# A change to a kernel

A Trainium2 kernel in raw Bass. Each change is traced through the code before it is run; then its result is given, and at the end why.

## The inputs

From the reference program:

~~~python
D_MODEL = 1024
BATCH = 1
SEQ = 256
DEPTH = 1
MEM_LEN = 256
D_CONV = D_MODEL
CONV_KERNEL = 31
D_SHORT = D_MODEL
SHORT_KERNEL = 3
D_POOL = D_MODEL
POOL_WINDOWS = (2, 4, 8, 16)
N_POOL_GROUPS = 4
POOL_GROUP = D_POOL // N_POOL_GROUPS
N_BRANCHES = 3
D_IN_PROJ = 2 * D_CONV + 3 * D_SHORT + D_POOL + N_BRANCHES * D_MODEL
N_XHEADS = 4
XHEAD_DIM = D_MODEL // N_XHEADS
N_EXPERTS = 32
TOP_K = 4
D_EXPERT = D_MODEL
SWIGLU_LIMIT = 7.0
SWIGLU_ALPHA = 1.702
EXPERT_BLOCK = 128
DEEPNORM_ALPHA = float((2 * DEPTH) ** 0.25)
DEEPNORM_BETA = float((8 * DEPTH) ** -0.25)
LN_EPS = 1e-5
DEPTH_2 = 2
HEAD_DIM = 64
N_SB_HEADS = 8
N_MOBA_HEADS = 8
N_ATT_HEADS = N_SB_HEADS + N_MOBA_HEADS
ATT_W = N_ATT_HEADS * HEAD_DIM
SB_QBLOCK = 128
MOBA_BLOCK = 256
MOBA_TOPK = 3
MOBA_QBLOCK = 32
N_RET_HEADS = 4
RET_DK = D_MODEL // N_RET_HEADS
RET_DV = 2 * RET_DK
RET_QK_W = N_RET_HEADS * RET_DK
RET_V_W = N_RET_HEADS * RET_DV
RET_CHUNK = 128
D_FF = -(-8 * D_MODEL // 768) * 256
def setup_inputs(seed=0):
    out = dict(first_inputs(seed))
    for name, value in second_inputs(seed + 1).items():
        if name != "x":
            out[name + "_2"] = value
    return out
def setup_inputs(seed=0):
    import zlib
    import numpy as np
    out = dict(_drawn_inputs(seed))
    spreads = {}
    factors = {'mem_ln_g': 4.962,
     'mem_ln_b': 2.891,
     'ln_a_b': 4.214,
     'b_a_out': 3.791,
     'b_gu': 8.0,
     'b_down': 8.0,
     'ret_gn_2': 2.883}
    for name, (base, spread) in spreads.items():
        noise = np.random.default_rng([zlib.crc32(name.encode()), seed]).standard_normal(out[name].shape)
        drawn = base * np.exp(spread * noise) if base else spread * noise
        out[name] = __import__('jax').numpy.asarray(drawn.astype(out[name].dtype))
    for name, factor in factors.items():
        out[name] = (out[name] * factor).astype(out[name].dtype)
    return out
~~~

## The kernel

This version passes the check below. Parts that the changes do not touch are left out, as marked.

~~~python
from contextlib import ExitStack
import concourse.bass as bass
import numpy as np
from concourse import mybir
F32 = mybir.dt.float32
F32R = mybir.dt.float32r
I32 = mybir.dt.int32
U32 = mybir.dt.uint32
ALU = mybir.AluOpType
ACT = mybir.ActivationFunctionType
AX_X = mybir.AxisListType.X
P = 128
D = 1024
T = 256
DC = D // P
TT = T // P
# ... lines 17 to 21 left out
BANKS = 4
TAPS_A, TAPS_B = 31, 3
# ... lines 24 to 26 left out
NEXP, TOPK = 32, 4
CAP = 64
# ... lines 29 to 32 left out
LN_EPS, RMS_EPS, GN_EPS = 1e-5, 1e-6, 1e-5
# ... lines 34 to 42 stand in the diff
PARAMS = [("b_in", 72), ("conv_a_w", TAPS_A * DC), ("conv_b_w", TAPS_B * DC), ("mem_ln_g", DC), ("mem_ln_b", DC),
          ("conv_a_b", DC), ("ln_a_g", DC), ("ln_a_b", DC), ("b_a_out", DC), ("pool_scale", DC), ("ln1_g", DC),
          ("ln1_b", DC), ("ln2_g", DC), ("ln2_b", DC), ("c_2", DC),
          ("norm_gains_2", 4 * DC), ("ret_gn_2", 16), ("ada_b_2", 96), ("b_gu", NEXP * 16)]
# ... lines 47 to 66 left out
        self.freed = []
# ... lines 68 to 71 left out
class Plan:
    def __init__(self):
        self.tiles = []
        self.units = []
# ... lines 76 to 97 left out
        b.units = []
# ... lines 99 to 126 left out
    def turn(self):
        b = Block()
        b.groups = [self.groups + q for q in range(4)]
        self.groups += 4
        for g in b.groups:
            self.products += 1
            self.done[g] = self.products
        return b
def build_program(nc, a, consts1, consts2, decay, params, rows, out):
    with ExitStack() as ctx:
        def sb(name, shape, dt=F32):
            return ctx.enter_context(nc.sbuf_tensor(name, shape, dt))
        sems = {}
        def sem(name):
            if name not in sems:
                sems[name] = ctx.enter_context(nc.semaphore(name))
            return sems[name]
        bank = [ctx.enter_context(nc.psum_tensor(f"bank{i}", [P, 512], F32)) for i in range(4)]
        pair = [ctx.enter_context(nc.psum_tensor(f"pair{i}", [P, 1024], F32)) for i in range(2)]
# ... lines 146 to 167 left out
        ones_at = sb("ones_at", [P, 32 + ADA_SUMS - 1])
# ... lines 169 to 178 left out
        def split_big(i, chunks=DC, at=0):
# ... lines 180 to 185 left out
        ident = k1("ident")
# ... lines 187 to 207 left out
        ada = []
        def ada_tiles(n):
# ... lines 210 to 219 stand in the diff
            branch_gate[name, i] = plan.block([(w_in, O_G + off + 512 * i, 512)])
# ... lines 221 to 229 left out
        pool_tile.freed = [("mm_done", plan.products)]
# ... lines 231 to 263 left out
        N1, PRODUCTS1, UNITS1 = len(plan.tiles), plan.products, len(plan.units)
        plan.shift = 2
        qkv_w, ret_w = a["att_w_qkv_2"][0], a["ret_w_in_2"][0]
        turn_h = [plan.turn()]
        aq, ak, av = [], [], []
# ... lines 269 to 277 stand in the diff
        ak.append(plan.block([(qkv_w, D + 512, 512)]))
        a_outs = plan_groups(1)
        rope_groups = plan_groups(2)
        a_outs += plan_groups(1)
# ... lines 282 to 288 stand in the diff
        gate_up, down = [], []
        def plan_feed_forward(layer):
            w = a["ffn_w_gate_up_2"][layer]
            turn_h.append(plan.turn())
# ... lines 293 to 319 left out
        evac = [sem(f"evacuated{i}") for i in range(BANKS)]
# ... lines 321 to 389 left out
        h_tok, acc = tokens(8), tokens(2)
# ... lines 391 to 395 left out
        actT = cut(e0 + 3584, 512).rearrange("p (c j) -> p c j", c=DC)
        last_actT = cut(e0, 512).rearrange("p (c j) -> p c j", c=DC)
        y_s, GT = cut(e0 + 4096, 512), cut(e0 + 4608, 256)
# ... lines 399 to 402 left out
        gateT = cut(r0 + 512, 256)
        bdown = cv_pad[:, :, :].rearrange("p c t -> p (c t)")[:, RH * T:RH * T + D]
# ... lines 405 to 415 left out
        nrounds = sb("nrounds", [P, 2], I32)
# ... lines 417 to 427 left out
        stats = small[:, 0:24].rearrange("p (i b s) -> p i b s", i=TT, b=2)
        moments = small[:, 24:28].rearrange("p (i m) -> p i m", i=TT)
        inv, warm = small[:, 30:32], small[:, 63:64]
        NSB = 8
        attn2, q2, kk2 = big(1), big(3), big(4)
# ... lines 433 to 444 left out
        rot_t = [cut(DC * T + 1024 * i, 1024).rearrange("p (h t) -> p h t", h=RH) for i in range(2)]
# ... lines 446 to 452 stand in the diff
        def ada_cols(s):
            n = len(ADA_SETS[s])
            return ada_bank[s][:, 0:4 * n].rearrange("p (q i) -> p q i", q=4)
        def mod_cols(s):
            i = ADA_SETS[s]
# ... lines 458 to 471 left out
        def split(name, src, high, low, turned=False):
# ... lines 473 to 488 left out
        s_h = [split("h0", big(6), x_high[:, :, :], x_low[:, :, :], True)]
# ... lines 490 to 495 left out
        def units_of(*blocks):
            return [u.n for b in blocks for u in b.units]
# ... lines 498 to 517 left out
        t_h = [Turn(turn_h[k], x_tok, scol(k), mcol(k // 2, 3 * (k % 2)), big(6), inv_diag) for k in range(4)]
# ... lines 519 to 635 left out
        def _(pe):
            def open_group(g):
                if g >= BANKS:
                    pe.wait_ge(evac[g % BANKS], g // BANKS)
                return bank[g % BANKS]
# ... lines 641 to 645 left out
            def feature(b, x, units=(0, 1, 2, 3, 4, 5), turned=None):
                for u in [b.units[i] for i in units if i < len(b.units)]:
                    g = b.groups[u.j]
                    acc_bank = open_group(g) if u.k0 == 0 else bank[g % BANKS]
                    pe.wait_ge(sem("w_low" if u.n else "first_low"), u.n + 1)
                    high, low = high_part(u), low_part(u)
                    if turned and u is b.units[0]:
                        first, pieces = splits[turned][0:2]
                        m = list(TURNED).index(turned)
                        for ch in range(2):
                            for k in range(u.kc):
                                if ch == 0 and k == 0:
                                    pe.wait_ge(sem("x_high"), first + 2)
                                if ch == 0:
                                    pe.wait_ge(sem(("turned_high_a", "turned_high_v")[k // 4]), 4 * m + k % 4 + 1)
                                for n, w in enumerate((high, low)):
                                    pe.matmul(acc_bank[:, ch * T:(ch + 1) * T], w[:, k, ch * P:(ch + 1) * P], x[0][:, k, :],
                                              start=k + n + ch == 0, stop=False, skip_group_check=True)
                        for k in range(u.kc):
                            if k % 4 == 0:
                                pe.wait_ge(sem("x_split"), first + 3 + k // 4)
                            for ch in range(2):
                                mm = pe.matmul(acc_bank[:, ch * T:(ch + 1) * T], high[:, k, ch * P:(ch + 1) * P],
                                               x[1][:, k, :], start=False, stop=k == b.kc - 1, skip_group_check=True)
                        mm.then_inc(sem("mm_done"), 1)
                        continue
                    for ch in range(2):
                        for k in range(u.kc):
                            kk = u.k0 + k
                            if u.n == 0 and ch == 0 and k == 4:
                                pe.wait_ge(sem("w_low"), 1)
                            if ch == 0 and u.j == 0 and kk == b.kc // 2 and x[2]:
                                pe.wait_ge(sem("x_split"), x[2])
                            for n, (w, xs) in enumerate(((high, x[0]), (high, x[1]), (low, x[0]))):
                                mm = pe.matmul(acc_bank[:, ch * T:(ch + 1) * T], w[:, k, ch * P:(ch + 1) * P],
                                               xs[:, kk, :], start=kk + ch + n == 0, stop=kk == b.kc - 1 and n == 2,
                                               skip_group_check=True)
                    mm.then_inc(sem("mm_done"), 1)
            def token(b, x, ready=None, units=(0, 1, 2, 3, 4, 5)):
# ... lines 685 to 688 left out
                for u, i in steps:
# ... lines 690 to 694 left out
                    for k in range(u.kc):
# ... lines 696 to 698 left out
                        if i == 0 and ready is not None:
                            name, before, chunks = ready
                            pe.wait_ge(sem(name), before + kk // chunks + 1)
# ... lines 702 to 705 left out
            def turn(t, between=None):
                for i in range(TT):
                    if i and between:
                        between()
                    pe.wait_ge(sem("tok_ready"), TT * t.n + i + 1)
                    for h in range(2):
                        turned = open_group(t.block.groups[2 * i + h])
                        for k in range(4):
                            c = 4 * h + k
                            x, dst = t.src[:, i, c * P:(c + 1) * P], turned[:, k * P:(k + 1) * P]
                            if t.scale:
                                mm = pe.matmul(dst, x, t.scale[i], start=True, stop=True)
                            else:
                                mm = pe.transpose(dst, x, ident)
                        mm.then_inc(sem("mm_done"), 1)
# ... lines 721 to 725 left out
            def norm_mean(n):
                for c in range(DC):
                    mm = pe.matmul(bank[4][:, 0:T], n.mean[:, :], n.src[:, c, :], start=c == 0, stop=c == DC - 1)
                mm.then_inc(sem("ln_mean"), 1)
            def norm_var(n):
                for c in range(DC):
                    if c % (DC // 2) == 0:
# ... lines 733 to 754 stand in the diff
                pe.wait_ge(sem("ada_taken"), s + 1)
                for q in range(4):
                    mm = pe.matmul(ada_cols(s)[:, q, :], ada_acc[:, q * P:(q + 1) * P], rows4[:, 0:len(ADA_SETS[s])],
                                   start=True, stop=True)
                mm.then_inc(sem("ada_reduced"), 1)
# ... lines 760 to 883 left out
            pe.matmul(bank[2][:, 0:NEXP], ones[:, :], mask[:, 1, :], start=False, stop=True).then_inc(sem("r_totals"), 1)
# ... lines 885 to 911 left out
            def turn_halves(it):
                for b in range(2):
                    pe.wait_ge(sem("m_gus"), it * 2 + (b + 1))
                    fours = gu_s[b].rearrange("p (m j) -> p j m", j=4)
                    for c in range(4):
                        mm = pe.transpose(bank[2 + b][:, c * P:(c + 1) * P], fours[:, c, :], ident)
                    mm.then_inc(sem("m_guturn"), 1)
            def turn_gates(e, dst=bank[5]):
                pe.wait_ge(sem("m_gsel"), e + 1)
# ... lines 921 to 927 stand in the diff
                    pe.wait_ge(sem("m_act"), e * 2 + (1 + t))
# ... lines 929 to 935 stand in the diff
                s, loads_in = place(e, t)
                pe.wait_ge(sem("m_act"), e * 2 + (1 + t))
                for j in range(4):
                    if j == 0:
                        pe.wait_ge(held_loaded[s], (loads_in + 1) * 16)
                    elif t and j == 2:
# ... lines 942 to 957 stand in the diff
                pe.wait_ge(sem("m_acc"), it * 4)
# ... lines 959 to 961 left out
# ... lines 962 to 971 stand in the diff
            expert_gate_up(0, range(RING))
            ada_reduce(0)
            pe.wait_ge(sem("r_gates"), 1)
            for i in range(TT):
                mm = pe.matmul(bank[5][0:NEXP, i * P:(i + 1) * P], gates[:, i, :], ident, start=True, stop=True)
# ... lines 977 to 982 left out
# ... lines 983 to 989 stand in the diff
# ... lines 990 to 992 left out
                scatter(e)
# ... lines 994 to 997 left out
# ... lines 998 to 1024 stand in the diff
                wait_evac(pe, aq[0].groups[p // 2])
                wait_evac(pe, ak[0].groups[p // 2])
# ... lines 1027 to 1088 left out
            def soft_out(m):
# ... lines 1090 to 1093 left out
                dst = open_group(g) if m % 2 == 0 else bank[g % BANKS]
# ... lines 1095 to 1097 left out
                                    soft_t[m % 2][:, j, :])
# ... lines 1099 to 1111 stand in the diff
            sb_scores(3)
            token(av[0], s_h[0], units=(1,))
            feature(aq[1], s_h[0], units=(0,))
# ... lines 1115 to 1125 left out
            feature(ak[1], s_h[0], units=(1,))
            sb_out(2)
            sb_out(3)
            token(av[1], s_h[0], units=(0,))
# ... lines 1130 to 1150 stand in the diff
                token(b, s_attn2)
            def feed_forward(layer):
                turn(t_h[2 * layer + 1])
                for i, b in enumerate(gate_up[layer]):
                    feature(b, s_h[2 * layer + 1], turned=None if i else ("h1", "h3")[layer])
# ... lines 1156 to 1184 left out
            def ret_turned(h):
                pe.wait_ge(sem("gn_x"), h + 1)
                for q, g in enumerate(ret_turn[h]):
                    dst = open_group(g)
                    for ch in range(2):
                        for i in range(TT):
                            f = RV * h + P * (2 * q + ch)
# ... lines 1192 to 1200 stand in the diff
            token(rv[2], s_h[2])
            ret_out(0)
            token(rv[3], s_h[2], units=(0,))
            ret_out(1)
            token(rv[3], s_h[2], units=(1,))
# ... lines 1206 to 1219 left out
        def _(act):
            steps = [0]
            def link(ins):
                steps[0] += 1
                ins.then_inc(sem("act_step"), 1)
                act.wait_ge(sem("act_step"), steps[0])
            highs = [0]
            def high_until(n):
                while highs[0] <= n:
# ... lines 1229 to 1232 left out
                    nc.scalar.activation(high_part(u), raw_part(u), ACT.Copy).then_inc(sem("w_high"), 1)
                    highs[0] += 1
            def split_high(name, turned=None, which=None):
                first, pieces, src, high, _ = splits[name]
                if first:
                    act.wait_ge(sem("x_split"), first)
                for k in which or range(pieces):
                    if turned:
                        wait_evac(act, turned.groups[k])
                    nc.scalar.activation(piece(high, k, pieces), piece(src, k, pieces), ACT.Copy).then_inc(sem("x_high"), 1)
# ... lines 1243 to 1246 left out
            def group(g, op):
# ... lines 1248 to 1250 left out
                ins.then_inc(evac[g % BANKS], 1)
# ... lines 1252 to 1255 left out
            def root(i, eps_col):
                stds[0] += 1
                act.wait_ge(sem("spread"), i + 1 + spreads[0])
                nc.scalar.activation(inv[:, i:i + 1], moments[:, i, 1:2], ACT.Sqrt,
                                     bias=eps[:, eps_col:eps_col + 1]).then_inc(sem("std"), 1)
                spreads[0] += 2 * i
            spreads, adds = [0], [0]
            def sum_squares(i, o=None):
                adds[0] += 1
                act.wait_ge(sem("resid"), adds[0])
                if o is None:
                    link(nc.scalar.activation(junk, x_tok[:, i, :], ACT.Square, accum_out=sums[:, 2 + i:3 + i]))
                    return
                link(nc.scalar.activation(junk[:, 0:512], x_tok[:, i, 512 * o:512 * (o + 1)], ACT.Square,
                                          accum_out=sums[:, 2 * o + i:2 * o + i + 1]))
                if o == 0:
                    link(nc.scalar.activation(sums[:, i:i + 1], sums[:, i:i + 1], ACT.Identity, scale=1.0 / D,
                                              bias=eps[:, 1:2]))
            def rms_root(i, whole=False):
                stds[0] += 1
                nc.scalar.activation(inv[:, i:i + 1], sums[:, 2 + i:3 + i], ACT.Sqrt, scale=1.0 / D,
                                     bias=eps[:, 1:2] if whole else sums[:, i:i + 1]).then_inc(sem("std"), 1)
            def ready_roots():
                nc.scalar.activation(warm, eps[:, 0:1], ACT.Sqrt)
            def turn_out(t, i):
# ... lines 1281 to 1284 left out
                ins.then_inc(evac[g % BANKS], 1)
# ... lines 1286 to 1292 left out
            def turn_out_last(t, name):
# ... lines 1294 to 1302 left out
                ins.then_inc(evac[g % BANKS], 1)
# ... lines 1304 to 1308 left out
            def gate_row_in(n):
                for o in range(2):
                    act.wait_ge(sem("gate_mm"), 2 * n + o + 1)
                    nc.scalar.activation(gate_row[:, 512 * o:512 * (o + 1)], bank[gate_banks[n][o]][:, :],
                                         ACT.Copy).then_inc(sem("gate_row"), 1)
# ... lines 1314 to 1325 left out
            def norm_square(n, blocks=None):
                if n.c:
                    act.wait_ge(sem("ln_cen"), n.c)
                for i, c in enumerate(halves(n.src)):
                    if blocks:
                        wait_evac_all(act, blocks[i:i + 1])
                    nc.scalar.activation(n.sq[:, c, :], n.src[:, c, :], ACT.Square).then_inc(sem("ln_sq"), 1)
            def norm_std(n):
                act.wait_ge(sem("ln_var"), n.n)
                if n.n > 1:
# ... lines 1336 to 1342 stand in the diff
                if s:
                    act.wait_ge(sem("ada_reduced"), s)
                nc.scalar.activation(ada_acc, ada_bank[s][:, :], ACT.Copy).then_inc(sem("ada_taken"), 1)
            act.wait_ge(sem("consts_set"), 3)
            nc.scalar.activation(warm, eps[:, 0:1], ACT.Copy)
            first = plan.units[0]
            for k in range(2):
# ... lines 1350 to 1352 left out
                nc.scalar.activation(high_part(first)[:, 4 * k:4 * k + 4, :], raw_part(first)[:, 4 * k:4 * k + 4, :],
                                     ACT.Copy).then_inc(sem("w_high" if k else "first_high"), 1)
# ... lines 1355 to 1452 left out
            def x_in(h):
                act.wait_ge(sem("x_out"), h + 1)
                nc.scalar.activation(attn[:, 2 * h:2 * h + 2, :].rearrange("p c t -> p (c t)"), bank[h][:, :],
                                     ACT.Copy).then_inc(sem("x_oT"), 1)
# ... lines 1457 to 1484 left out
            def rows_in(it):
                act.wait_ge(sem("m_gather"), it + 1)
                nc.scalar.activation(xg_s, bank[4][:, :], ACT.Copy).then_inc(sem("m_xg"), 1)
            def inputs_in(it):
                act.wait_ge(sem("m_xturn"), it + 1)
                nc.scalar.activation(xgT.rearrange("p h c j -> p c h j"),
                                     bank[6][:, :].rearrange("p (c h j) -> p c h j", c=4, h=2),
                                     ACT.Copy).then_inc(sem("m_xgT"), 1)
            def halves_in(it):
                act.wait_ge(sem("tiles_taken"), taken(it, RING - 1) + 1)
                for b in range(2):
                    nc.scalar.activation(gu_s[b], bank[b][:, :], ACT.Copy).then_inc(sem("m_gus"), 1)
# ... lines 1497 to 1501 left out
                                         ACT.Sigmoid, scale=SWISH).then_inc(sem("m_sig"), 1)
# ... lines 1503 to 1511 stand in the diff
            act.wait_ge(sem("r_gateT"), 1)
            nc.scalar.activation(gateT[0:NEXP, :], bank[5][0:NEXP, 0:T], ACT.Copy).then_inc(sem("r_gateT_in"), 1)
# ... lines 1514 to 1519 left out
            with act.Fori(0, rest) as e:
# ... lines 1521 to 1523 left out
                gates_in(e)
# ... lines 1525 to 1547 stand in the diff
                turn_rms(t_h[2 * layer + 1], ("h1", "h3")[layer])
                for i, b in enumerate(gate_up[layer]):
# ... lines 1550 to 1554 left out
                    nc.scalar.activation(ff_s[i % 2], bank[g % BANKS][:, :], ACT.Silu).then_inc(evac[g % BANKS], 1)
# ... lines 1556 to 1558 left out
            def sb_copy(p):
                act.wait_ge(sem("a_z"), p + 1)
                nc.scalar.activation(a_z[p], heads2[p % 2], ACT.Copy, scale=HD ** -0.5).then_inc(sem("a_zs"), 1)
# ... lines 1562 to 1570 left out
            def sb_in(k):
                act.wait_ge(sem("a_o"), 2 * k + 2)
                nc.scalar.activation(attn2[:, 2 * k:2 * k + 2, :].rearrange("p c t -> p (c t)"),
                                     bank[a_outs[k] % BANKS][:, :], ACT.Copy).then_inc(evac[a_outs[k] % BANKS], 1)
# ... lines 1575 to 1583 left out
            def soft_turned(m):
# ... lines 1585 to 1587 left out
                nc.scalar.activation(soft_t[m % 2], heads2[1], ACT.Copy).then_inc(sem("b_pT"), 1)
            def soft_in(k):
                act.wait_ge(sem("b_o"), 2 * k + 2)
# ... lines 1591 to 1597 stand in the diff
            sb_copy(1)
# ... lines 1599 to 1625 left out
                wait_evac(act, g)
# ... lines 1627 to 1635 stand in the diff
            soft_in(1)
            for g in b_outs:
                wait_evac(act, g)
            split_high("attn2", which=(1,))
            high_until(units_of(ao[0])[1])
            first_squares(ao)
# ... lines 1642 to 1644 left out
            high_until(units_of(rq[0])[1])
# ... lines 1646 to 1652 stand in the diff
                                     bias=eps[:, 2:3]).then_inc(sem("gn_std"), 1)
# ... lines 1654 to 1659 left out
            def ret_silu(h, j):
                g, c = rg[h].groups[j], 4 * h + 2 * j
                complete(g)
                nc.scalar.activation(ret_g[:, c:c + 2, :].rearrange("p c t -> p (c t)"), bank[g % BANKS][:, :],
                                     ACT.Silu).then_inc(evac[g % BANKS], 1)
            def ret_high(h):
                act.wait_ge(sem("ret_gated"), h + 1)
                nc.scalar.activation(ret_split[0][:, 4 * h:4 * h + 4, :], ret_g[:, 4 * h:4 * h + 4, :],
                                     ACT.Copy).then_inc(sem("ret_high"), 1)
# ... lines 1669 to 1703 left out
        def _(dve):
            steps = [0]
            def link(ins):
                steps[0] += 1
                ins.then_inc(sem("dve_step"), 1)
                dve.wait_ge(sem("dve_step"), steps[0])
            V = nc.vector
            lows = [0]
            def low_until(n):
                while lows[0] <= n:
                    u = plan.units[lows[0]]
                    dve.wait_ge(sem("w_high"), u.n + 1)
                    V.tensor_tensor(low_part(u), raw_part(u), high_part(u).bitcast(F32), ALU.subtract).then_inc(sem("w_low"), 1)
                    lows[0] += 1
            def split_low(name, which=None):
                first, pieces, src, high, low = splits[name]
                for k in which or range(pieces):
                    dve.wait_ge(sem("x_high"), first + k + 1)
                    V.tensor_tensor(piece(low, k, pieces), piece(src, k, pieces), piece(high, k, pieces).bitcast(F32),
                                    ALU.subtract).then_inc(sem("x_split"), 1)
# ... lines 1724 to 1730 left out
            def norm_finish(n, affine=True):
# ... lines 1732 to 1734 left out
                for i, half_chunks in enumerate(halves(mid)):
                    src, m = n.src[:, half_chunks, :], mid[:, half_chunks, :]
# ... lines 1737 to 1747 left out
            def conv_until(n):
                while taps[0] < n:
                    m = taps[0]
                    pair, tap, c = m // (2 * TAPS_A), m % (2 * TAPS_A) // 2, 2 * (m // (2 * TAPS_A)) + m % 2
# ... lines 1752 to 1774 left out
            def measure(i, b, src):
                V.bn_stats(stats[:, i, b, :], src[:, i, 512 * b:512 * (b + 1)]).then_inc(sem("measured"), 1)
                measures[0] += 1
            measures = [0]
            spreads, inverses = [0], [0]
            def spread(i):
                dve.wait_ge(sem("measured"), measures[0])
# ... lines 1782 to 1792 left out
            def scale_diag(t, i):
                invert(i)
                V.tensor_scalar(t.scale[i], ident, inv[:, i:i + 1], None, ALU.mult).then_inc(sem("tok_ready"), 1)
# ... lines 1796 to 1801 left out
            def turn_out_last(t, name):
                g, parts = turned_part(t, 1, 1)
                dve.wait_ge(sem("mm_done"), plan.done[g])
                first, _, src, high, low = splits[name]
# ... lines 1806 to 1850 left out
            V.memset(ones_at[:, ADA_SUMS - 1:ADA_SUMS], 1.0).then_inc(sem("ones_at"), 1)
# ... lines 1852 to 2104 left out
            for q in range(4):
                i, f = q // 2, slice((q % 2) * 512, (q % 2 + 1) * 512)
                V.tensor_scalar(acc[:, i, f], h_tok[:, i, f], ALPHA, None, ALU.mult).then_inc(sem("m_acc"), 1)
            dve.wait_ge(sem("m_acc"), 4)
# ... lines 2109 to 2113 left out
                ins.then_inc(sem("m_gsel"), 1)
# ... lines 2115 to 2135 left out
            def accumulate(e):
                for q in range(4):
                    dve.wait_ge(sem("m_scatter"), e * 4 + (q + 1))
                    i, f = q // 2, slice((q % 2) * 512, (q % 2 + 1) * 512)
                    V.tensor_tensor(acc[:, i, f], acc[:, i, f], bank[4 + q][:, :], ALU.add).then_inc(sem("m_acc"), 1)
                dve.wait_ge(sem("m_acc"), e * 4 + 8)
# ... lines 2142 to 2144 left out
            with dve.Fori(0, rest) as e:
# ... lines 2146 to 2148 left out
                activate(e + 1, 0)
# ... lines 2150 to 2185 stand in the diff
                    dve.wait_ge(sem("x_split"), splits[name][0] + splits[name][1])
                if n:
                    dve.wait_ge(sem("gate_mm"), 2 * n)
                for c in range(DC):
                    ins = V.tensor_scalar(gate_diag[:, c * P:(c + 1) * P], ident, mcol(layer, j)(c), None, ALU.mult)
# ... lines 2191 to 2203 left out
            def ada_in(s):
# ... lines 2205 to 2216 stand in the diff
                        dve.wait_ge(loaded[t.slot], t.loaded)
                        if m >= 4:
                            dve.wait_ge(sem("ada_row"), m // 4)
                        V.tensor_scalar(dst, w, c, None, ALU.mult).then_inc(sem("ada_sum"), 1)
                    else:
                        dve.wait_ge(sem("ada_sum"), ada_steps[0])
                        V.scalar_tensor_tensor(out=dst, in0=w, scalar=c, in1=dst, op0=ALU.mult,
                                               op1=ALU.add).then_inc(sem("ada_sum"), 1)
# ... lines 2225 to 2240 left out
            def rope(n):
                X, c, g = (q2, kk2)[n // 2], 4 + 2 * (n % 2), rope_groups[n]
                dve.wait_ge(sem("rope_mm"), n + 1)
                V.tensor_tensor(half(rope_t), half(bank[g % BANKS][:, :]), bcast(k2("rope_sin", T), 2),
                                ALU.mult).then_inc(evac[g % BANKS], 1)
# ... lines 2246 to 2260 left out
            def soft_scale(m):
# ... lines 2262 to 2264 left out
                for i in range(2):
                    s = soft[k][:, :, P * i:P + 2 * P * i]
                    r = bsum[k][:, 2 * i:2 * i + 2].rearrange("p (h o) -> p h o", o=1).to_broadcast([P, 2, P + P * i])
# ... lines 2268 to 2274 stand in the diff
            sb_abs(1)
# ... lines 2276 to 2302 left out
            soft_mask(3)
# ... lines 2304 to 2314 stand in the diff
                        low_until(max(plan.unit_of[g], ahead(g) - o))
# ... lines 2316 to 2318 left out
                        V.tensor_tensor(k, bank[g % BANKS][:, :], gate_row[:, 512 * o:512 * (o + 1)],
                                        ALU.mult).then_inc(evac[g % BANKS], 1)
# ... lines 2321 to 2337 left out
            def feed_forward(layer):
                low_until(units_of(gate_up[layer][0])[1])
                gate_diags(2 * layer + 1, layer, 5, ("h1", "h3")[layer])
                for i, b in enumerate(gate_up[layer]):
# ... lines 2342 to 2347 left out
                    V.tensor_tensor(ff_h[i % 2], bank[g % BANKS][:, :], ff_s[i % 2],
                                    ALU.mult).then_inc(evac[g % BANKS], 1)
# ... lines 2350 to 2380 left out
            for n_, (X, blocks) in enumerate(((q2, rq), (kk2, rk))):
# ... lines 2382 to 2390 left out
                link(V.tensor_tensor(x1, x1, rot_t[0], ALU.subtract))
# ... lines 2392 to 2399 stand in the diff
                dve.wait_ge(sem("ret_omm"), h + 1)
                for i in range(TT):
                    ins = V.bn_stats(gn_stats[:, h, i, :], bank[4 + 2 * (h % 2) + i][:, :])
# ... lines 2403 to 2422 left out
            for h in range(RH):
                low_until(units_of(rg[h + 1] if h + 1 < RH else ro[0])[1])
                for q, g in enumerate(ret_turn[h]):
# ... lines 2426 to 2432 left out
                    ins.then_inc(evac[g % BANKS], 1)
# ... lines 2434 to 2451 left out
                G.memset(gateT[rows, :], 0.0).then_inc(sem("rest_zero"), 1)
# ... lines 2453 to 2513 left out
~~~

## The check

Each version is built for the chip and then run in the instruction-level simulator with its race detector on. The run must end, and the outputs must be finite and agree with the reference within bounds. A version can fail by a data race, a semaphore race, a deadlock, NaN or inf, wrong values, a read of memory that it has not written, or a refusal by the build. The simulator fills memory that was never written with NaN and refuses most reads of bytes that still belong to an earlier tile. The race detector takes semaphore waits and drains, with what follows from them, as order. Queue order serves between TensorE's matmuls and transposes, except in the row-tile case below; on another engine it does not order a compute instruction's write after an earlier compute instruction's read, whatever the distance. It also counts as data races, when nothing orders them, two engines on one PSUM bank and 32-partition quadrant, reads included; two matmuls from different row tiles of one tiling mode into one bank and quadrant; and two Pool instructions in which different Q7 cores both read or both write the same 16 partitions, the cores being counted from each operand's start partition. A wait on an engine's compute instruction covers its earlier compute instructions. Most reads of SBUF or PSUM bytes last written under another tensor's name are refused, padding included.

## Change 1, to the kernel above

~~~diff
--- before.py
+++ after.py
@@ -34,9 +34,9 @@
 NEG = -1e30
 FF = 2816
 FC = FF // P
-BIAS = (2, 3, 5, 6)
-ADA_SETS = (range(0, 12), range(12, 14), range(14, 16), range(16, 24))
-ADA_SUMS = len(ADA_SETS[3])
+BIAS_ROUND = 1
+ADA_SETS = (range(0, 12), range(12, 16), range(16, 24))
+ADA_SUMS = len(ADA_SETS[2])
 ADA_WIDTH = 12
 HD = 64
 RH, RV = 4, 512
@@ -210,10 +210,10 @@
             for _ in range(n):
                 i = len(ada)
                 t = plan.tile([(a["ada_w_2"][i // 12][:, (i % 12) * 512:(i % 12) * 512 + 512], 0, DC)])
-                if i < ADA_SETS[3].start:
+                if i < ADA_SETS[2].start:
                     t.freed = [("ada_product", i + 1)]
                 else:
-                    t.freed = [("ada_sum", DC * (i - ADA_SETS[3].start + 1))]
+                    t.freed = [("ada_sum", DC * (i - ADA_SETS[2].start + 1))]
                 ada.append(t)
         branch_gate, branch_out = {}, {}
         def plan_gate(name, off, i):
@@ -269,9 +269,7 @@
         def plan_groups(n):
             plan.groups += n
             return [plan.groups - n + k for k in range(n)]
-        ada_tiles(1)
         aq.append(plan.block([(qkv_w, 0, 512)]))
-        ada_tiles(1)
         ak.append(plan.block([(qkv_w, D, 512)]))
         av.append(plan.block([(qkv_w, 2 * D, 512)], token=True))
         aq.append(plan.block([(qkv_w, 512, 512)]))
@@ -282,7 +280,7 @@
         av.append(plan.block([(qkv_w, 2 * D + 512, 512)], token=True))
         rope_groups += plan_groups(2)
         plan.stop()
-        ada_tiles(len(ADA_SETS[2]))
+        ada_tiles(len(ADA_SETS[1]))
         ada_group = plan_groups(1)[0]
         b_outs = plan_groups(2)
         ao = [plan.block([(a["att_w_o_2"][0], 512 * i, 512)], token=True, by_half=i == 1) for i in range(2)]
@@ -446,7 +444,7 @@
         gn_stats = rstd[:, 0:48].rearrange("p (h i s) -> p h i s", h=RH, i=TT)
         gn_moments = rstd[:, 48:64].rearrange("p (h i m) -> p h i m", h=RH, i=TT)
         gn_inv, gn_shift = (rstd[:, 64 + 8 * k:72 + 8 * k].rearrange("p (h i) -> p h i", h=RH) for k in range(2))
-        ada_bank = (bank[7], bank[5], bank[ada_group % BANKS], bank[6])
+        ada_bank = (bank[7], bank[ada_group % BANKS], bank[6])
         beside = spare[:, :, :].rearrange("p j n -> p (j n)")
         ada_sums = beside[:, 0:2 * D].rearrange("p (s n) -> p s n", s=4)
         gate_banks = ((4, 6), (4, 5), (4, 5), (4, 5))
@@ -733,22 +731,23 @@
                         pe.wait_ge(sem("ln_sq"), 2 * n.n - 1 + c // (DC // 2))
                     mm = pe.matmul(bank[5][:, 0:T], n.mean[:, :], n.sq[:, c, :], start=c == 0, stop=c == DC - 1)
                 mm.then_inc(sem("ln_var"), 1)
-            def ada_product(i):
+            def ada_product(i, chunks=range(DC)):
                 s = [i in members for members in ADA_SETS].index(True)
                 j, last = i - ADA_SETS[s].start, i == ADA_SETS[s].stop - 1
                 arrived(ada[i])
-                for k in range(DC):
+                for k in chunks:
                     o, at_col = 32 * (k % 4), 32 * k + ADA_WIDTH - 1 - j
                     mm = pe.matmul(ada_bank[s][o:o + 32, :], silu_c[:, at_col:at_col + 32], at(ada[i])[:, k, :],
                                    start=j == 0 and k < 4, stop=last and k >= 4, skip_group_check=True)
-                mm.then_inc(sem("ada_product"), 1)
+                if chunks[-1] == DC - 1:
+                    mm.then_inc(sem("ada_product"), 1)
             def ada_rows(h):
                 last = h == ADA_SUMS // 4 - 1
                 pe.wait_ge(sem("ones_at"), 1)
                 pe.wait_ge(sem("ada_sum"), 4 * DC * (h + 1))
                 for q in range(4):
                     at_col = ADA_SUMS - 1 - (4 * h + q)
-                    mm = pe.matmul(ada_bank[3][32 * q:32 * q + 32, :], ones_at[:, at_col:at_col + 32], ada_sums[:, q, :],
+                    mm = pe.matmul(ada_bank[2][32 * q:32 * q + 32, :], ones_at[:, at_col:at_col + 32], ada_sums[:, q, :],
                                    start=h == 0, stop=last, skip_group_check=True)
                 mm.then_inc(sem("ada_row"), 1)
             def ada_reduce(s):
@@ -921,7 +920,7 @@
                 for i in range(TT):
                     mm = pe.transpose(dst[:, i * P:(i + 1) * P], Gsel[i], ident)
                 mm.then_inc(sem("m_gturn"), 1)
-            def down_proj(e, tiles=(0, 1)):
+            def down_proj(e, tiles=(0, 1), dst=bank[7]):
                 for t in tiles:
                     b_in, loads_in = place(e, RING + t)
                     pe.wait_ge(held_loaded[b_in], loads_in * 16)
@@ -929,7 +928,7 @@
                     for j in range(4):
                         k = 4 * t + j
                         for o in range(2):
-                            mm = pe.matmul(bank[7][64 * o:64 * o + 64, :], actT[:, k, :],
+                            mm = pe.matmul(dst[64 * o:64 * o + 64, :], actT[:, k, :],
                                            down_held[b_in][:, j, 512 * o:512 * o + 512], start=k == 0, stop=k == DC - 1)
                     mm.then_inc(sem("tiles_taken"), 1)
             def down_last(e, t):
@@ -942,16 +941,27 @@
                         pe.wait_ge(sem("last_rows"), 16)
                     k = 4 * t + j
                     for o in range(2):
-                        mm = pe.matmul(bank[1][64 * o:64 * o + 64, :], last_actT[:, k, :],
+                        mm = pe.matmul(bank[2][64 * o:64 * o + 64, :], last_actT[:, k, :],
                                        down_held[s][:, j, 512 * o:512 * o + 512], start=k == 0, stop=k == DC - 1)
                 mm.then_inc(sem("tiles_taken"), 1)
-            def scatter(e):
+            def begin_sums(q):
+                i, f = q // 2, slice((q % 2) * 512, (q % 2 + 1) * 512)
+                pe.matmul(bank[4 + q][:, :], ident, acc[:, i, f], start=True, stop=False, skip_group_check=True)
+            def bias_rows(q):
+                pe.matmul(bank[4 + q][:, :], gateT[:, (q // 2) * P:(q // 2 + 1) * P],
+                          bdown[:, (q % 2) * 512:(q % 2 + 1) * 512], start=True, stop=False)
+            def scatter(e, begun=False, stop=True):
                 pe.wait_ge(sem("m_ys"), e + 1)
                 pe.wait_ge(sem("m_gt"), e + 1)
+                biased = isinstance(e, int) and e == BIAS_ROUND
+                if biased:
+                    pe.wait_ge(sem("rest_zero"), 2)
                 for q in range(4):
                     i, o = q // 2, 64 * (q % 2)
-                    pe.matmul(bank[4 + q][:, :], GT[o:o + 64, i * P:(i + 1) * P], y_s[o:o + 64, :], start=True,
-                              stop=True).then_inc(sem("m_scatter"), 1)
+                    if biased:
+                        bias_rows(q)
+                    pe.matmul(bank[4 + q][:, :], GT[o:o + 64, i * P:(i + 1) * P], y_s[o:o + 64, :],
+                              start=not (begun or biased), stop=stop, skip_group_check=begun).then_inc(sem("m_scatter"), 1)
             def take_expert(it):
                 pe.wait_ge(sem("m_xgT"), it + 1)
                 expert_gate_up(it, (0, 1))
@@ -962,10 +972,6 @@
             def finish_expert(e):
                 turn_gates(e)
                 down_proj(e)
-            def bias_rows(q):
-                pe.matmul(bank[BIAS[q]][:, :], gateT[:, (q // 2) * P:(q // 2 + 1) * P],
-                          bdown[:, (q % 2) * 512:(q % 2 + 1) * 512], start=True,
-                          stop=True).then_inc(sem("r_bias"), 1)
             gather(0, True)
             turn_inputs(0)
             pe.wait_ge(sem("m_xgT"), 1)
@@ -983,7 +989,6 @@
             pe.wait_ge(sem("m_acc"), 4)
             pe.wait_ge(sem("mod_ready"), 1)
             pe.wait_ge(sem("rounds_ready"), 1)
-            n = pe.value_load(nrounds[0:1, 0:1], min_val=1, max_val=T // CAP)
             rest = pe.value_load(nrounds[0:1, 1:2], min_val=NEXP - 2, max_val=T // CAP * NEXP - 2)
             def round_of(e):
                 take_expert(e + 1)
@@ -998,27 +1003,23 @@
             pe.wait_ge(sem("m_xgT"), rest + 2)
             expert_gate_up(rest + 1, (0, 1))
             pe.wait_ge(sem("m_acc"), rest * 4 + 4)
-            pe.wait_ge(sem("rest_zero"), 2)
             for q in range(4):
-                bias_rows(q)
+                begin_sums(q)
             expert_gate_up(rest + 1, (2, 3))
-            pe.wait_ge(sem("b_acc"), 4)
-            turn_gates(rest)
-            down_proj(rest, (0,))
+            pe.wait_ge(sem("m_gus"), rest * 2 + 4)
+            turn_gates(rest, bank[1])
+            down_proj(rest, (0,), bank[0])
             turn_halves(rest + 1)
-            down_proj(rest, (1,))
-            turn_gates(rest + 1, bank[0])
+            down_proj(rest, (1,), bank[0])
+            turn_gates(rest + 1, bank[1][:, T:2 * T])
             down_last(rest + 1, 0)
-            scatter(rest)
+            scatter(rest, True, False)
             down_last(rest + 1, 1)
-            pe.wait_ge(sem("m_acc"), rest * 4 + 8)
-            scatter(rest + 1)
+            scatter(rest + 1, True)
             def causal_out(dst, v_cols, probs, n_rows=P):
                 pe.matmul(dst[:, 0:T], v_cols(0), probs[:, 0:T], start=True, stop=False)
                 return pe.matmul(dst[:, P:T], v_cols(1), probs[:, T:T + P], start=False, stop=True)
-            pe.wait_ge(sem("m_acc"), rest * 4 + 10)
-            ada_product(12)
-            turn(t_h[0], lambda: ada_product(13))
+            turn(t_h[0])
             def head_rows(j):
                 return slice(HD * j, HD * j + HD)
             def sb_scores(p):
@@ -1099,13 +1100,9 @@
                 mm.then_inc(sem("b_o"), 1)
             feature(aq[0], s_h[0], turned="h0")
             gate_rows(0)
-            feature(ak[0], s_h[0], units=(0,))
-            ada_reduce(1)
-            feature(ak[0], s_h[0], units=(1,))
-            pe.wait_ge(sem("m_acc"), n * (4 * NEXP) + 4)
+            feature(ak[0], s_h[0])
             pe.wait_ge(sem("gate_row"), 2)
             sb_scores(0)
-            pe.wait_ge(sem("ada_in"), 1)
             sb_scores(1)
             token(av[0], s_h[0], units=(0,))
             sb_scores(2)
@@ -1130,21 +1127,27 @@
             rope_swap(2)
             rope_swap(3)
             token(av[1], s_h[0], units=(1,))
+            first_chunks, last_chunks = range(0, DC // 2), range(DC // 2, DC)
             soft_scores(0)
+            open_group(ada_group)
+            ada_product(12, first_chunks)
             soft_scores(1)
+            ada_product(12, last_chunks)
             soft_scores(2)
-            open_group(ada_group)
-            ada_product(14)
+            ada_product(13)
             soft_turn(0)
+            ada_product(14, first_chunks)
             soft_out(0)
             soft_scores(3)
-            ada_product(15)
+            ada_product(14, last_chunks)
             soft_turn(1)
+            ada_product(15, first_chunks)
             soft_out(1)
-            ada_reduce(2)
+            ada_product(15, last_chunks)
             soft_turn(2)
             soft_out(2)
             soft_turn(3)
+            ada_reduce(1)
             soft_out(3)
             split_ready("attn2")
             for b in ao:
@@ -1192,9 +1195,9 @@
                             mm = pe.transpose(dst[:, ch * T + i * P:ch * T + (i + 1) * P], ret_x[:, i, f:f + P], ident)
                     mm.then_inc(sem("mm_done"), 1)
             token(rv[0], s_h[2])
-            ada_reduce(3)
+            ada_reduce(2)
             token(rv[1], s_h[2])
-            pe.wait_ge(sem("ada_in"), 2)
+            pe.wait_ge(sem("ada_in"), 1)
             pe.wait_ge(sem("ret_rot"), 2)
             for h in range(RH):
                 ret_scores(h)
@@ -1336,7 +1339,7 @@
                     act.wait_ge(sem("ln_out"), 2 * (n.n - 1))
                 nc.scalar.activation(rstd[:, :], bank[5][:, 0:T], ACT.Sqrt, scale=1.0 / D, bias=n.eps).then_inc(sem("ln_std"), 1)
             def ada_take(s):
-                if s == 3:
+                if s == 2:
                     act.wait_ge(sem("ada_row"), ADA_SUMS // 4)
                 else:
                     act.wait_ge(sem("ada_product"), ADA_SETS[s].stop)
@@ -1503,9 +1506,9 @@
             def gates_in(e, src=bank[5]):
                 act.wait_ge(sem("m_gturn"), e + 1)
                 nc.scalar.activation(GT, src[:, 0:T], ACT.Copy).then_inc(sem("m_gt"), 1)
-            def outputs_in(e):
+            def outputs_in(e, src=bank[7]):
                 act.wait_ge(sem("tiles_taken"), taken(e, RING + 1) + 1)
-                nc.scalar.activation(y_s, bank[7][:, :], ACT.Copy).then_inc(sem("m_ys"), 1)
+                nc.scalar.activation(y_s, src[:, :], ACT.Copy).then_inc(sem("m_ys"), 1)
             ada_take(0)
             rows_in(0)
             inputs_in(0)
@@ -1525,23 +1528,23 @@
                 outputs_in(e)
                 sigmoids(e + 1)
             halves_in(rest + 1)
-            gates_in(rest)
+            gates_in(rest, bank[1])
             sigmoids(rest + 1)
-            outputs_in(rest)
+            outputs_in(rest, bank[0])
             ready_roots()
             act.wait_ge(sem("m_scatter"), rest * 4 + 4)
-            gates_in(rest + 1, bank[0])
+            gates_in(rest + 1, bank[1][:, T:2 * T])
             act.wait_ge(sem("tiles_taken"), taken(rest, RING + 1) + 3)
-            nc.scalar.activation(y_s, bank[1][:, :], ACT.Copy).then_inc(sem("m_ys"), 1)
+            nc.scalar.activation(y_s, bank[2][:, :], ACT.Copy).then_inc(sem("m_ys"), 1)
             root(0, 0)
             sum_squares(0)
             rms_root(0, True)
+            root(1, 0)
             high_until(units_of(aq[0])[0])
-            root(1, 0)
+            sum_squares(1)
+            rms_root(1, True)
             turn_out(t_h[0], 0)
             split_high("h0", t_h[0].block, (0, 1))
-            sum_squares(1)
-            rms_root(1, True)
             turn_out_last(t_h[0], "h0")
             high_until(units_of(aq[0])[1])
             def feed_forward(layer):
@@ -1591,7 +1594,6 @@
                 nc.scalar.activation(attn2[:, 4 + 2 * k:6 + 2 * k, :].rearrange("p c t -> p (c t)"),
                                      bank[b_outs[k] % BANKS][:, :], ACT.Copy).then_inc(evac[b_outs[k] % BANKS], 1)
             copy_features(aq[:1], q2)
-            ada_take(1)
             gate_row_in(0)
             copy_features(ak[:1], kk2)
             sb_copy(0)
@@ -1627,9 +1629,9 @@
             split_high("attn2", which=(0,))
             soft_exp(2)
             soft_turned(1)
-            ada_take(2)
             soft_exp(3)
             soft_turned(2)
+            ada_take(1)
             soft_in(0)
             soft_turned(3)
             high_until(units_of(ao[0])[0])
@@ -1646,7 +1648,7 @@
             turn_rms(t_h[2], "h2")
             copy_features(rq, q2)
             copy_features(rk, kk2)
-            ada_take(3)
+            ada_take(2)
             def gn_root(h):
                 act.wait_ge(sem("gn_spread"), h + 1)
                 nc.scalar.activation(gn_inv[:, h, :], gn_moments[:, h, :, 1], ACT.Sqrt,
@@ -2150,36 +2152,31 @@
                 activate(e + 1, 1)
                 accumulate(e)
             select_gated(rest)
-            for q in range(4):
-                dve.wait_ge(sem("r_bias"), q + 1)
-                i, f = q // 2, slice((q % 2) * 512, (q % 2 + 1) * 512)
-                V.tensor_tensor(acc[:, i, f], acc[:, i, f], bank[BIAS[q]][:, :], ALU.add).then_inc(sem("b_acc"), 1)
-            dve.wait_ge(sem("b_acc"), 4)
             dve.wait_ge(sem("m_gturn"), rest + 1)
             select_gated(rest + 1)
             activate(rest + 1, 0, last_actT)
             activate(rest + 1, 1, last_actT)
-            accumulate(rest)
             dve.wait_ge(sem("rows_in"), 48)
             dve.wait_ge(sem("mod_ready"), 1)
             g3, b3 = rows_3[:, 0:D], rows_3[:, D:2 * D]
-            for i in range(TT):
+            def measure_sums(i):
                 for o in range(2):
-                    q = 2 * i + o
-                    dve.wait_ge(sem("m_scatter"), rest * 4 + (q + 5))
-                    f = slice(o * 512, (o + 1) * 512)
-                    V.tensor_tensor(acc[:, i, f], acc[:, i, f], bank[4 + q][:, :], ALU.add).then_inc(sem("m_acc"), 1)
-                    dve.wait_ge(sem("m_acc"), rest * 4 + (q + 9))
-                    measure(i, o, acc)
-                    if q == 2:
-                        scale_diag(t_h[0], 0)
+                    dve.wait_ge(sem("m_scatter"), rest * 4 + (2 * i + o + 5))
+                    V.bn_stats(stats[:, i, o, :], bank[4 + 2 * i + o][:, :]).then_inc(sem("measured"), 1)
+                    measures[0] += 1
                 spread(i)
                 dve.wait_ge(sem("spread"), spreads[0])
-                link(V.scalar_tensor_tensor(out=acc[:, i, :], in0=acc[:, i, :], scalar=moments[:, i, 0:1], in1=g3,
+                link(V.scalar_tensor_tensor(out=acc[:, i, :], in0=pair[i][:, :], scalar=moments[:, i, 0:1], in1=g3,
                                             op0=ALU.subtract, op1=ALU.mult))
+            def finish_rows(i):
                 invert(i)
                 V.scalar_tensor_tensor(out=x_tok[:, i, :], in0=acc[:, i, :], scalar=inv[:, i:i + 1], in1=b3,
                                        op0=ALU.mult, op1=ALU.add).then_inc(sem("resid"), 1)
+            measure_sums(0)
+            finish_rows(0)
+            measure_sums(1)
+            scale_diag(t_h[0], 0)
+            finish_rows(1)
             turn_out(t_h[0], 0)
             def gate_diags(n, layer, j, name):
                 if name:
@@ -2205,12 +2202,12 @@
                 dve.wait_ge(sem("ada_reduced"), s + 1)
                 m, bias = mod_cols(s)
                 V.tensor_tensor(m, ada_cols(s), bias, ALU.add).then_inc(
-                    evac[ada_group % BANKS] if s == 2 else sem("ada_in"), 1)
+                    evac[ada_group % BANKS] if s == 1 else sem("ada_in"), 1)
             ada_steps = [0]
             def ada_sum(n):
                 for _ in range(n):
                     m, k = ada_steps[0] // DC, ada_steps[0] % DC
-                    t = ada[ADA_SETS[3].start + m]
+                    t = ada[ADA_SETS[2].start + m]
                     dst, w = ada_sums[:, m % 4, :], at(t)[:, k, :]
                     c = silu_c[:, 32 * k + ADA_WIDTH - 1:32 * k + ADA_WIDTH]
                     if k == 0:
@@ -2268,7 +2265,6 @@
                     ins = V.tensor_tensor(s, s, r, ALU.mult)
                 ins.then_inc(sem("b_prob"), 1)
             low_until(units_of(av[0])[0])
-            ada_in(1)
             dve.wait_ge(sem("c2_in"), 32)
             low_until(units_of(av[0])[1])
             sb_abs(0)
@@ -2304,11 +2300,11 @@
             soft_scale(2)
             split_low("attn2", (0,))
             soft_scale(3)
-            ada_in(2)
+            low_until(units_of(ao[0])[0])
+            split_low("attn2", (1,))
+            ada_in(1)
             wait_evac(dve, ada_group)
             scales(2)
-            low_until(units_of(ao[0])[0])
-            split_low("attn2", (1,))
             def add_gated(n, blocks, then, last=False):
                 for o, b in enumerate(blocks):
                     for i, g in enumerate(b.groups):
@@ -2392,8 +2388,8 @@
                 V.tensor_tensor(x2, x2, rot_t[1], ALU.add).then_inc(sem("ret_rot"), 1)
                 dve.wait_ge(sem("ret_rot"), n_ + 1)
             low_until(units_of(rv[2])[1])
-            ada_in(3)
-            dve.wait_ge(sem("ada_in"), 2)
+            ada_in(2)
+            dve.wait_ge(sem("ada_in"), 1)
             scales(3)
             gate_diags(2, 1, 2, None)
             def gn_measure(h):
~~~

### Trace

1. Hunks, in order.
 - `BIAS` becomes `BIAS_ROUND`; `ADA_SETS` has three sets (0–11, 12–15, 16–23).
 - `ada_tiles`: the freed index uses set 2. The two early tiles go; four come after `plan.stop()`.
 - `ada_bank`: set 1 in the `ada_group` bank, set 2 in bank 6.
 - `ada_product` takes chunks; `ada_rows` uses `ada_bank[2]`.
 - `down_proj` takes `dst`; `down_last` moves from bank 1 to bank 2.
 - New `begin_sums` (banks 4–7); `bias_rows` moves into `scatter`.
 - PE tail: `b_acc` and two `m_acc` waits go, an `m_gus` wait comes; gates move to bank 1, `down_proj(rest)` to bank 0.
 - PE attention: set-1 products between the soft steps.
 - ACT: `gates_in`/`outputs_in` sources, order of roots, `ada_take` numbers.
 - DVE: bias additions and last accumulations go; statistics come straight from PSUM through `pair[i]`; `ada_in` renumbered.

2. Ada sets. `ADA_SETS[2]` is 16–23, so `ADA_SUMS` stays 8 and bank 6 stays its bank. Set 1 has four tiles, 12–15. `ada_product(12, first_chunks)` starts with k = 0..3, one per 32-partition quadrant; tile 15's last chunks have k = 4..7 with `stop`. The semaphore rises once per tile, at `chunks[-1] == DC - 1`, so `ada_take(1)` waits for 16. `ada_in` is now raised only by set 2, and both waits ask for 1. Set 1 raises the `ada_group` evacuation, which `wait_evac(dve, ada_group)` takes. The counts agree.

3. Entry to the tail. `m_acc` is 4 after the initial scaling and rises by 4 per round, so after rounds 0..rest-1 it is `rest * 4 + 4`, which PE awaits before `begin_sums`. DVE has then finished reading banks 4–7 and writing `acc`. Banks 4 and 6 also serve `rows_in` and `inputs_in` of round rest+1; `pe.wait_ge(sem("m_xgT"), rest + 2)` follows both on ACT. Bank 5's gates and bank 7's outputs of round rest-1 were awaited through `m_gt` and `m_ys`. `begin_sums` writes free banks.

4. Accumulation flags. `begin_sums(q)` starts bank 4+q; `scatter(rest, True, False)` adds with start False; `scatter(rest + 1, True)` adds and stops. For each q the 64-row operand has the same offset o in both scatters, so no second 64-row tile enters that bank. The identity matmul spans all 128 rows, another tiling mode. Each bank holds acc plus two scatters, as the removed additions produced.

5. Bias. Does any call pass the integer 1? `scatter` adds the bias only if `isinstance(e, int) and e == BIAS_ROUND`. The lines that call `round_of` on PE are left out; nothing is concluded from them. The operand `gateT` rows 0–31 are written by ACT before its loop, and `scatter(1)` waits for `m_gt` 2, raised after that write. `rest_zero` is awaited. The wait for the `bdown` load is not printed.

6. Banks 0 and 1 at the tail. `halves_in(rest + 1)` raises `m_gus` to 2·(rest+2) = `rest * 2 + 4`, which PE now awaits before `turn_gates(rest, bank[1])`. The halves' reads of banks 0 and 1 are over. `down_proj(rest, ..., bank[0])` is read by `outputs_in(rest, bank[0])`, and `scatter(rest)` waits for its `m_ys`.

7. Bank 1 is used twice: is ACT's first read over before PE's second write? PE issues:
 - `turn_gates(rest, bank[1])`, columns 0–255, `m_gturn` = rest+1;
 - `down_proj(rest, (0,), bank[0])`;
 - `turn_halves(rest + 1)`;
 - `down_proj(rest, (1,), bank[0])`;
 - `turn_gates(rest + 1, bank[1][:, T:2 * T])`, columns 256–511 of the same 2 KiB bank.
 ACT, after `m_gturn` reaches rest+1, runs `nc.scalar.activation(GT, src[:, 0:T], ACT.Copy).then_inc(sem("m_gt"), 1)` on bank 1.
 The two touch different columns, but the Trainium skill's page on PSUM says that a different address in the same bank and quadrant still collides, and that guarding goes by bank × quadrant. All 128 partitions are used, so all four quadrants are shared.

8. Which wait could order that read before that write?
 - `m_gt` for rest+1 is awaited only in `scatter(rest)`, after the second `turn_gates`.
 - `down_proj(rest)` waits for `held_loaded` and for `m_act` up to `rest * 2 + 2`. The activations of round rest are done in the last DVE loop trip, before `select_gated(rest)`, so they precede this gate turn.
 - `turn_halves(rest + 1)` waits for `m_gus` up to `rest * 2 + 4`, raised by `halves_in(rest + 1)`, which ACT runs before `gates_in(rest, bank[1])`.
 - `turn_gates(rest + 1, ...)` waits for `m_gsel` rest+2. DVE raises it in `select_gated(rest + 1)`, preceded by `dve.wait_ge(sem("m_gturn"), rest + 1)`. That wait is on PE's transpose, not on ACT's copy. The inside of `select_gated` is mostly left out, but its printed call site has no `m_gt` wait.
 - `held_loaded` counts weight loads; no printed line ties those to `m_gt`.
 So PE → DVE → PE runs beside PE → ACT with no join before the second write. The version before used bank 5 for the first gates and bank 0 for the second; the shared bank is new. The matmuls between take time, but time is not an order.

9. The reverse pair: `gates_in(rest + 1, ...)` waits for `m_scatter` rest·4+4 and `m_gturn` rest+2, so it follows the second transpose. No further PE write to bank 1 comes before `scatter(rest + 1)` takes its `m_gt`. Only the pair of step 7 is open.

10. `down_last` into bank 2: it waits for `m_act` `rest * 2 + 3`, raised after `activate(rest + 1, 0, last_actT)`. Whether the second activation also reads bank 2 is left out. ACT reads bank 2 after `tiles_taken`, and `scatter(rest + 1)` waits for `m_ys`.

11. DVE tail. `bn_stats` for q waits for `m_scatter` `rest * 4 + q + 5`, exactly the second scatter. The subtraction reads `pair[i]`, taken as banks 4+2i and 5+2i (the alias is not printed): one PSUM input, legal on VectorE. `acc` is overwritten after PE read it in `begin_sums`, covered by `m_scatter`. ACT's order of roots is 0, rms 0, 1, rms 1; DVE inverts `finish_rows(0)`, `scale_diag`, `finish_rows(1)` in that order, so there is no cycle. `tok_ready` comes after both subtractions have been awaited through `link`, covering later reuse of banks 4–7.

12. Weighing: the counts, the accumulation and the row order hold as printed. The bias call and the `bdown` wait rest on unseen lines. The printed order leaves ACT's copy of bank 1 and PE's transpose into bank 1 unordered on every schedule, and the detector counts two engines on one bank and quadrant. The forecast is a data race there; the remaining doubt is a wait inside the unseen part of `select_gated`.

Verdict before the run: it fails with a data race (chance of passing: 27 in 100).

### Result

The version failed with a data race.

~~~text
PsumBankConflict: PSUM bank conflict (core 0): PE WRITE(bank1) and the earlier Activation READ(bank1) both use PSUM bank 1, partitions 0-31, and nothing orders them: the earlier instruction is Activation instruction #463 and engine PE is only synchronized with Activation instructions through #462.
Prior Instruction I-10572 : ACT Activation wait:S[m_gturn]>=R[Activation_tmp_10562] out=[dt.float32@arena_set+10752:[[18432, 128], [1, 256]]] in=[dt.float32@bank1_set:[[512, 128], [1, 256]], 0, 1, 0] func=ActivationFunctionType.Copy  update:S[m_gt]++1
Current Instruction I-4784 :  PE Matmult wait:S[m_gsel]>=R[PE_tmp_4681] out=[dt.float32@bank1_set+256:[[512, 128], [1, 128]]] in=[dt.float32@c1_set:[[1632, 128], [1, 128]], dt.float32@arena_set+11136:[[18432, 128], [1, 128]]] start_tensor_calc=True stop_tensor_calc=True is_transpose=True tile_size=(128, 128) tile_position=(0, 0) 
~~~

## Trying a fix

Steps 7 and 8 found this fault. Activation instruction #463 (I-10572), which raises `m_gt`, is the first gates' copy; PE's I-4784 is the second `turn_gates`, synchronized only through #462. PE must await that copy's `m_gt`, `rest + 1`, before reusing bank 1.

~~~diff
--- before.py
+++ after.py
@@ -1012,4 +1012,5 @@
             turn_halves(rest + 1)
             down_proj(rest, (1,), bank[0])
+            pe.wait_ge(sem("m_gt"), rest + 1)
             turn_gates(rest + 1, bank[1][:, T:2 * T])
             down_last(rest + 1, 0)
~~~

`gates_in(rest, bank[1])` raises `m_gt` to `rest + 1`, so its read ends before the second transpose. It needs only `m_gturn` from the first, already issued, so no cycle arises; the next increment follows `scatter(rest)`. The new risk is a fault so far hidden: `down_last` in bank 2 beside an unseen read by the activations, the `pair` alias, or the moved set-1 products. These look sound where printed, so passing is likelier than not. Chance of passing: 75 in 100.

The patched version passed the check.

The run confirms that the awaited `m_gt` closes the pair and that no further fault shows in the simulator; the patched version was not run on a chip. The patch cures the fault and keeps both gate sets in bank 1. It gives up the overlap of ACT's copy with the second transpose. The forecast's "It needs only `m_gturn`" fits the copy's own wait; ACT's queue puts `halves_in(rest + 1)`, with its `tiles_taken` wait, before it.

## Why change 1 failed

The deciding rule is the checker's: two engines on one PSUM bank and quadrant conflict, whatever the columns, unless something orders them. The Trainium skill's PSUM page states it for the hardware too. Before the change, separate banks protected these lines, so the late `m_gt` wait in `scatter(rest)` was early enough.

On a chip, the PSUM page says an actual overlap raises `PSUM_COLLISION` and the reader mostly gets wrong data. Whether the two would overlap in time was not run.

The trace in hindsight. Steps 7 and 8 decided it, and the values recounted there hold: `m_gus` at `rest * 2 + 4`, `m_act` at `rest * 2 + 2`, `m_gsel` at `rest + 2`.

Step 8 left open a wait inside the unseen part of `select_gated`; the message settles that nothing orders the pair. Step 5's bias call and `bdown` load, step 10's possible bank 2 read by the second activation, and step 11's `pair[i]` alias rested on left-out lines. The patched version keeps those lines and passes, so the check does not object to them; it settles nothing about a chip. No second fault showed.

When a change puts two products into separate columns of one PSUM bank and they share a 32-partition quadrant, and the other engine's read of the first does not itself wait for the second, find the wait, or the chain of waits, that orders that read before the TensorE write of the second. A wait on the first product's own completion does not cover its reader.
